# Modulated hybrid block: gated linear attention, convolution, spatial gating, feed-forward

A Trainium2 kernel in Tile, and a series of changes to it. Each change is traced through the code, then its result is given.

The kernel handles 17 tiles of 128 tokens in phases that hand data on through DRAM tiles such as `hT_d`, `ss_d` and `mix_d`. The first phase normalizes and modulates each tile, computes decays, chunk states and intra-chunk attention, and stores them. The second takes tile 0, then walks the others backwards, and writes the attention, convolution and spatial-gating parts of `mix_d`, with the convolution's taps interleaved as steps of a generator called `pending`. The last phases project `mix_d` with `w_out`, add the residual and run the feed-forward layers, with float32 products built by `mm3` from a high and a low part. Tile derives all semaphores from reads and writes of tiles; scratch comes from rotating slots such as `raw` (3), `xp` (3) and `cacc` (1), and matmul results from two groups of four PSUM banks.

## The inputs

The reference program's inputs, by name, type and shape:

~~~text
x_prompt: float32 [1, 128, 1024]
x_sample: float32 [1, 2048, 1024]
c: float32 [1, 1024]
state_gla: float32 [1, 1, 2, 4, 64, 128]
c_ctx: float32 [1024]
w_mod: float32 [1, 1024, 6144]
b_mod: float32 [1, 6144]
norm1_g: float32 [1, 1024]
w_in: float32 [1, 1024, 2592]
w_a_gate: float32 [1, 2, 16, 256]
b_a_gate: float32 [1, 2, 256]
a_norm_g: float32 [1, 128]
w_dw: float32 [1, 31, 1, 256]
b_ln_g: float32 [1, 256]
b_ln_b: float32 [1, 256]
c_ln_g: float32 [1, 256]
c_ln_b: float32 [1, 256]
w_s: float32 [1, 4, 128, 128]
b_s: float32 [1, 4, 128]
w_out: float32 [1, 1024, 1024]
norm2_g: float32 [1, 1024]
w_ff1: float32 [1, 1024, 4096]
w_ff2: float32 [1, 4096, 1024]
final_g: float32 [1024]
~~~

## The kernel

This version passes the check below.

~~~python
from contextlib import ExitStack
import concourse.bass as bass
import concourse.tile as tile
from concourse import mybir
from concourse.masks import make_identity
from concourse._compat import with_exitstack
F32 = mybir.dt.float32
F32R = mybir.dt.float32r
U32 = mybir.dt.uint32
AF = mybir.ActivationFunctionType
ALU = mybir.AluOpType
AX = mybir.AxisListType
PSUM = bass.MemoryType.PSUM
DRAM = bass.MemoryType.DRAM
P = 128
D = 1024
KD = D // P
NT = 17
NTOK = NT * P
H = 4
DK = 64
DV = 128
CH = 64
W_CONV = 31
PAD = W_CONV // 2
ROW = 64
DFF = 4096
EPS = 1e-6
C_LR = 1536
C_GLU = 1568
C_UV = 2080
GELU_A = 1.0 / 0.044715
GELU_S = 0.7978845608028654 * 0.044715
@with_exitstack
def tile_hybrid(
    ctx: ExitStack,
    tc: tile.TileContext,
    x_prompt, x_sample, c, state_gla, c_ctx, w_mod, b_mod, norm1_g, w_in,
    w_a_gate, b_a_gate, a_norm_g, w_dw, b_ln_g, b_ln_b, c_ln_g, c_ln_b,
    w_s, b_s, w_out, norm2_g, w_ff1, w_ff2, final_g,
    y_prompt, y_sample, new_state,
):
    nc = tc.nc
    V, S, G, T = nc.vector, nc.scalar, nc.gpsimd, nc.tensor
    ld = nc.sync
    st = nc.gpsimd
    def x_rows(t):
        return x_prompt[0] if t == 0 else x_sample[0, (t - 1) * P:t * P, :]
    def y_rows(t):
        return y_prompt[0] if t == 0 else y_sample[0, (t - 1) * P:t * P, :]
    def act(out, in_, func, scale=1.0, bias=0.0, **kw):
        S.activation(out=out, in_=in_, func=func, scale=scale, bias=bias, **kw)
    def stt(out, in0, scalar, in1, op0, op1):
        V.scalar_tensor_tensor(out=out, in0=in0, scalar=scalar, in1=in1, op0=op0, op1=op1)
    dram = ctx.enter_context(tc.tile_pool(name="dram", bufs=1, space=DRAM))
    hT_d = [dram.tile([P, 2, KD, P], F32R, name=f"hT_d{t}") for t in range(NT)]
    qd_d = [dram.tile([P, 512], F32, name=f"qd_d{t}") for t in range(NT)]
    oi_d = [dram.tile([P, 512], F32, name=f"oi_d{t}") for t in range(NT)]
    ss_d = [dram.tile([P, 512], F32, name=f"ss_d{n}") for n in range(2 * NT)]
    mix_d = [dram.tile([P, KD, P], F32, name=f"mix_d{t}") for t in range(NT)]
    x1_d = [dram.tile([P, D], F32, name=f"x1_d{t}") for t in range(NT)]
    mod_d = dram.tile([2, 4096], F32, name="mod_d")
    h2_d = [dram.tile([P, 2, KD, P], F32R, name=f"h2_d{t}") for t in range(NT)]
    const = ctx.enter_context(tc.tile_pool(name="const", bufs=1))
    ident = const.tile([P, P], F32, name="ident")
    make_identity(nc, ident)
    dec = const.tile([P, NT, H, 2], F32, name="dec")
    mhalf = const.tile([P, H], F32, name="mhalf")
    V.memset(mhalf, -0.5)
    S.preload_act_table_set("natural_log_exp_and_others")
    rawp = ctx.enter_context(tc.tile_pool(name="rawp", bufs=1))
    psp = ctx.enter_context(tc.tile_pool(name="psp", bufs=4, space=PSUM))
    def raw():
        return rawp.tile([P, D], F32, tag="raw", name="raw", bufs=3)
    def xp_tile():
        return rawp.tile([P, 1536], F32, tag="xp", name="xp", bufs=3)
    def cacc():
        return rawp.tile([P, D], F32, tag="cacc", name="cacc", bufs=1)
    def zbank():
        return psp.tile([P, 512], F32, tag="z", name="z", bufs=4)
    def gbank():
        return psp.tile([P, 512], F32, tag="g", name="g", bufs=4)
    def rstd_of(out, ss, n, eps=EPS):
        V.tensor_scalar(out, ss, 1.0 / n, eps, op0=ALU.mult, op1=ALU.add)
        G.tensor_tensor(out=out, in0=out, in1=mhalf[:, 0:out.shape[-1]], op=ALU.pow)
    def gelu2(out, ps, tmp):
        act(tmp, ps, AF.Square)
        stt(tmp, tmp, GELU_A, ps, ALU.add, ALU.mult)
        act(tmp, tmp, AF.Tanh, scale=GELU_S)
        stt(out, tmp, 1.0, ps, ALU.add, ALU.mult)
    def fm_cols(pool, vec, n, name):
        t_ = pool.tile([P, n], F32, name=name)
        ld.dma_start(out=t_, in_=vec.rearrange("(k p) -> p k", p=P), allow_slow_non_contiguous=True)
        return t_
    def split(hi, lo, src):
        S.copy(out=hi, in_=src)
        V.tensor_tensor(out=lo, in0=src, in1=hi.bitcast(F32), op=ALU.subtract)
    def mm3(ps, lh, ll, rh, rl, first, last):
        T.matmul(ps, lh, rh, start=first, stop=False)
        T.matmul(ps, lh, rl, start=False, stop=False)
        T.matmul(ps, ll, rh, start=False, stop=last)
    with ExitStack() as p1:
        wp = p1.enter_context(tc.tile_pool(name="wp1", bufs=1))
        cp = p1.enter_context(tc.tile_pool(name="cp1", bufs=1))
        sb = p1.enter_context(tc.tile_pool(name="sb1", bufs=2))
        cs = cp.tile([16, P], F32, name="cs")
        ld.dma_start(out=cs[0:8], in_=c_ctx.rearrange("(k p) -> k p", p=P))
        ld.dma_start(out=cs[8:16], in_=c[0].rearrange("(k p) -> k p", p=P))
        sg0 = cp.tile([16, P], F32, name="sg0")
        act(sg0, cs, AF.Abs)
        act(sg0, sg0, AF.Exp, scale=-1.0)
        act(sg0, sg0, AF.Ln, bias=1.0)
        stt(sg0, cs, 0.0, sg0, ALU.min, ALU.subtract)
        act(sg0, sg0, AF.Exp)
        V.tensor_tensor(out=sg0, in0=sg0, in1=cs, op=ALU.mult)
        pc = gbank()
        T.transpose(pc[:, 0:16], sg0, ident[0:16, 0:16])
        sc = cp.tile([P, 2, KD], F32, name="sc")
        V.tensor_copy(out=sc.rearrange("p c k -> p (c k)"), in_=pc[:, 0:16])
        def prep_load(t):
            xt = xp_tile()[:, 0:D]
            ld.dma_start(out=xt, in_=x_rows(t))
            xn = xp_tile()[:, 0:D]
            ssq = sb.tile([P, 1], F32, name="ssq", bufs=4)
            act(xn, xt, AF.Square, accum_out=ssq)
            rstd_of(ssq, ssq, D)
            V.tensor_scalar(xn, xt, ssq, None, op0=ALU.mult)
            return xn
        xn0 = prep_load(0)
        bm = cp.tile([2, 2 * D], F32, name="bm")
        ld.dma_start(out=bm, in_=b_mod[0:1, 0:2 * D].broadcast_to([2, 2 * D]))
        g1 = fm_cols(cp, norm1_g[0], KD, "g1")
        pm = [zbank() for _ in range(4)]
        for k in range(KD):
            for hf_ in range(2):
                wm = raw()
                ld.dma_start(out=wm, in_=w_mod[0, k * P:(k + 1) * P, hf_ * D:(hf_ + 1) * D])
                for q in range(2):
                    T.matmul(pm[2 * hf_ + q][0:2, :], sc[:, :, k], wm[:, q * 512:(q + 1) * 512],
                             start=k == 0, stop=k == KD - 1)
        for q in range(4):
            V.tensor_tensor(out=bm[:, q * 512:(q + 1) * 512], in0=pm[q][0:2, :], in1=bm[:, q * 512:(q + 1) * 512],
                            op=ALU.add)
        pc = gbank()
        for o in range(16):
            T.transpose(pc[:, 2 * o:2 * o + 2], bm[:, o * P:(o + 1) * P], ident[0:2, 0:2])
        sh1 = cp.tile([P, 2, KD], F32, name="sh1")
        s1 = cp.tile([P, 2, KD], F32, name="s1")
        pcv = pc[:, 0:32].rearrange("p (a k c) -> p a c k", a=2, c=2)
        V.tensor_copy(out=sh1, in_=pcv[:, 0])
        for cd in range(2):
            stt(s1[:, cd, :], pcv[:, 1, cd, :], 1.0, g1, ALU.add, ALU.mult)
        wh, wl = [], []
        rlr = cp.tile([P, KD, 32], F32, name="rlr")
        ld.dma_start(out=rlr, in_=w_in[0, :, C_LR:C_LR + 32].rearrange("(k p) n -> p k n", p=P))
        for k in range(KD):
            rw = raw()
            ld.dma_start(out=rw, in_=w_in[0, k * P:(k + 1) * P, 0:D])
            a_h = wp.tile([P, 1056], F32R, name=f"wh{k}")
            a_l = wp.tile([P, 1056], F32R, name=f"wl{k}")
            split(a_h[:, 0:768], a_l[:, 0:768], rw[:, 0:768])
            split(a_h[:, 784:1040], a_l[:, 784:1040], rw[:, 768:1024])
            for i, o in ((0, 768), (1, 1040)):
                split(a_h[:, o:o + 16], a_l[:, o:o + 16], rlr[:, k, i * 16:(i + 1) * 16])
            wh.append(a_h)
            wl.append(a_l)
        wg = cp.tile([P, H, 2, DK], F32R, name="wg")
        wgf = sb.tile([P, H, 2, DK], F32, name="la")
        V.memset(wgf, 0.0)
        for base in (0, 32, 64):
            for z in range(2):
                ld.dma_start(out=wgf[base + 16 * z:base + 16 * (z + 1), :, z, :],
                             in_=w_a_gate[0, z].rearrange("r (h k) -> r h k", h=H))
        for z in range(2):
            ld.dma_start(out=wgf[96:97, :, z, :], in_=b_a_gate[0, z:z + 1].rearrange("o (h k) -> o h k", h=H))
            ld.dma_start(out=wgf[97:98, :, z, :], in_=b_a_gate[0, z:z + 1].rearrange("o (h k) -> o h k", h=H))
        wgh = sb.tile([P, H, 2, DK], F32R, name="la")
        S.copy(out=wgh, in_=wgf)
        V.tensor_tensor(out=wg, in0=wgf, in1=wgh.bitcast(F32), op=ALU.subtract)
        S.copy(out=wg[0:64], in_=wgh[0:64].bitcast(F32))
        S.copy(out=wg[96:97], in_=wgh[96:97].bitcast(F32))
        tri = [cp.tile([P, P], F32, name=f"tri{z}") for z in range(2)]
        msk = [cp.tile([P, H, CH], F32, name=f"msk{z}") for z in range(2)]
        for z in range(2):
            G.memset(tri[z], 1.0 / 16.0)
            sgn = 1 if z == 0 else -1
            G.affine_select(out=tri[z], in_=tri[z], pattern=[[sgn, P]], compare_op=ALU.is_ge,
                            fill=0.0, base=0, channel_multiplier=-sgn)
            G.memset(tri[z][0:64, 64:128], 0.0)
            G.memset(tri[z][64:128, 0:64], 0.0)
            for h in range(H):
                V.tensor_copy(out=msk[z][0:64, h, :], in_=tri[z][0:64, 0:64])
                V.tensor_copy(out=msk[z][64:128, h, :], in_=tri[z][64:128, 64:128])
        NB = 2
        lrT = [cp.tile([P, P], F32R, name=f"lrT{i}") for i in range(NB)]
        atm = [[cp.tile([P, H, CH], F32, name=f"atm{z}{i}") for i in range(NB)] for z in range(2)]
        abd = [cp.tile([P, H, P], F32, name=f"abd{i}") for i in range(NB)]
        for i in range(NB):
            V.memset(lrT[i][96:98, :].bitcast(F32), 1.0)
            for z in range(2):
                G.memset(atm[z][i], 0.0)
            G.memset(abd[i], 0.0)
        oneh = cp.tile([P, 2, 2], F32, name="oneh")
        V.memset(oneh, 0.0)
        V.memset(oneh[:, 0, 0:1], 1.0)
        V.memset(oneh[:, 1, 1:2], 1.0)
        macc = [None]
        def mod_half(b, half):
            c0 = 2 * D + b * 512
            if half == 0:
                macc[0] = cacc().rearrange("p (c n) -> p c n", c=2)
            acc = macc[0]
            for kq in range(2):
                k0 = half * 4 + kq * 2
                wm = raw().rearrange("p (k n) -> p k n", k=2)
                ld.dma_start(out=wm, in_=w_mod[0, k0 * P:(k0 + 2) * P, c0:c0 + 512]
                             .rearrange("(k p) n -> p k n", p=P))
                for kk in range(2):
                    k = k0 + kk
                    for cd in range(2):
                        if k == 0:
                            V.tensor_scalar(acc[:, cd, :], wm[:, kk, :], sc[:, cd, k:k + 1], None, op0=ALU.mult)
                        else:
                            stt(acc[:, cd, :], wm[:, kk, :], sc[:, cd, k:k + 1], acc[:, cd, :], ALU.mult, ALU.add)
            if half == 1:
                pr = gbank()
                for cd in range(2):
                    T.matmul(pr[0:2, :], oneh[:, cd, :], acc[:, cd, :], start=cd == 0, stop=cd == 1)
                br = sb.tile([2, 512], F32, name="br", bufs=1)
                ld.dma_start(out=br, in_=b_mod[0:1, c0:c0 + 512].broadcast_to([2, 512]))
                V.tensor_tensor(out=br, in0=pr[0:2, :], in1=br, op=ALU.add)
                st.dma_start(out=mod_d[:, b * 512:(b + 1) * 512], in_=br)
        def new_ss():
            return sb.tile([P, 512], F32, name="ss", bufs=4)
        s_cur = new_ss()
        V.memset(s_cur[0:64, :], 0.0)
        s_prev = None
        ctx_b = None
        def prep(t, xn):
            cd = 0 if t == 0 else 1
            hf = sb.tile([P, KD, P], F32, name="hf", bufs=1)
            hT = sb.tile([P, 2, KD, P], F32R, name="hT", bufs=3)
            for kh in range(2):
                pt = gbank()
                for kk in range(4):
                    k = kh * 4 + kk
                    T.transpose(pt[:, kk * P:(kk + 1) * P], xn[:, k * P:(k + 1) * P], ident)
                for kk in range(4):
                    k = kh * 4 + kk
                    act(hf[:, k, :], pt[:, kk * P:(kk + 1) * P], AF.Identity, scale=s1[:, cd, k:k + 1],
                        bias=sh1[:, cd, k:k + 1])
                ks = slice(kh * 4, kh * 4 + 4)
                split(hT[:, 0, ks], hT[:, 1, ks], hf[:, ks])
            st.dma_start(out=hT_d[t], in_=hT)
            return hT
        hT_next = prep(0, xn0)
        for t in range(NT):
            hT = hT_next
            if t + 1 < NT:
                hT_next = prep(t + 1, prep_load(t + 1))
            i = t % NB
            pz = zbank()
            for k in range(KD):
                mm3(pz, hT[:, 0, k], hT[:, 1, k], wh[k][:, 0:512], wl[k][:, 0:512], k == 0, k == KD - 1)
            qk = sb.tile([P, 2, H, 2, DK], F32, name="qk", bufs=1)
            for a in range(2):
                src = pz[:, a * 256:(a + 1) * 256].rearrange("p (h k) -> p h k", h=H).unsqueeze(2) \
                    .broadcast_to([P, H, 2, DK])
                if a == 0:
                    S.mul(qk[:, 0], src, DK ** -0.5)
                else:
                    S.copy(out=qk[:, 1], in_=src)
            plr = [zbank() for _ in range(2)]
            for half in range(2):
                w0 = 512 + half * 272
                for k in range(KD):
                    mm3(plr[half][:, 0:272], hT[:, 0, k], hT[:, 1, k], wh[k][:, w0:w0 + 272], wl[k][:, w0:w0 + 272],
                        k == 0, k == KD - 1)
            lr = sb.tile([P, 32], F32, name="lr")
            v_sb = sb.tile([P, 512], F32, name="v_sb", bufs=2)
            for half in range(2):
                V.tensor_copy(out=lr[:, half * 16:(half + 1) * 16], in_=plr[half][:, 256:272])
                S.copy(out=v_sb[:, half * 256:(half + 1) * 256], in_=plr[half][:, 0:256])
            pt = gbank()
            T.transpose(pt[0:32, 0:P], lr, ident)
            lt = lrT[i]
            S.copy(out=lt[0:32, :], in_=pt[0:32, 0:P])
            V.tensor_tensor(out=lt[32:64, :], in0=pt[0:32, 0:P], in1=lt[0:32, :].bitcast(F32), op=ALU.subtract)
            S.copy(out=lt[64:96, :], in_=lt[0:32, :].bitcast(F32))
            pl = gbank()
            T.matmul(pl, lt[0:98, :], wg[0:98].rearrange("p h z k -> p (h z k)"), start=True, stop=True)
            la = sb.tile([P, H, 2, DK], F32, name="la")
            laf = la.rearrange("p h z k -> p (h z k)")
            act(laf, pl, AF.Abs)
            act(laf, laf, AF.Exp, scale=-1.0)
            act(laf, laf, AF.Ln, bias=1.0)
            stt(laf, pl, 0.0, laf, ALU.min, ALU.subtract)
            pb = gbank()
            pbv = pb.rearrange("p (h t) -> p h t", h=H)
            for h in range(H):
                for z in range(2):
                    T.matmul(pbv[z * 64:(z + 1) * 64, h, :], la[:, h, z, :], tri[z], start=True, stop=True)
            qd = sb.tile([P, H, P], F32, name="qd", bufs=2)
            kd = sb.tile([P, H, P], F32, name="kd", bufs=2)
            ke = sb.tile([P, H, P], F32, name="ke", bufs=1)
            bl = sb.tile([P, H, 2], F32, name="bl")
            pbc = pb.rearrange("p (h c t) -> p h c t", h=H, c=2)
            V.tensor_copy(out=bl[0:64], in_=pbc[0:64, :, :, CH - 1])
            V.tensor_copy(out=bl[64:128], in_=pbc[64:128, :, :, 0])
            act(kd, pbv, AF.Exp, scale=-1.0)
            act(qd, pbv, AF.Exp)
            V.tensor_tensor(out=ke.rearrange("p h (c t) -> p (h c) t", c=2),
                            in0=bl.rearrange("p h c -> p (h c)").unsqueeze(2).broadcast_to([P, 8, CH]),
                            in1=pb.rearrange("p (a t) -> p a t", a=8), op=ALU.subtract)
            act(dec[:, t], bl, AF.Exp)
            act(ke, ke, AF.Exp)
            pq = [gbank().rearrange("p (h t) -> p h t", h=H) for _ in range(2)]
            for a in (1, 0):
                for h in range(H):
                    T.transpose(pq[a][:, h, :], qk[:, a, h].rearrange("p z k -> p (z k)"), ident)
            V.tensor_tensor(out=kd, in0=kd, in1=pq[1], op=ALU.mult)
            V.tensor_tensor(out=qd, in0=qd, in1=pq[0], op=ALU.mult)
            V.tensor_tensor(out=ke, in0=ke, in1=pq[1], op=ALU.mult)
            st.dma_start(out=qd_d[t], in_=qd.rearrange("p h t -> p (h t)"))
            for z in range(2):
                pa = gbank().rearrange("p (h t) -> p h t", t=CH)
                zz = slice(z * 64, (z + 1) * 64)
                for h in range(H):
                    for cc in range(2):
                        cs_ = slice(cc * CH, (cc + 1) * CH)
                        T.matmul(pa[cs_, h, :], kd[zz, h, cs_], qd[zz, h, cs_], start=True, stop=True)
                V.copy_predicated(atm[z][i], msk[z].bitcast(U32), pa[:, 0:H, :])
            for cc in range(2):
                cs_ = slice(cc * CH, (cc + 1) * CH)
                G.tensor_tensor(out=abd[i][cs_, :, cs_], in0=atm[0][i][cs_], in1=atm[1][i][cs_], op=ALU.add)
            pk = gbank()
            for h in range(H):
                T.transpose(pk[:, h * P:(h + 1) * P], ke[:, h, :], ident)
            kT = sb.tile([P, 512], F32, name="kT", bufs=1)
            S.copy(out=kT, in_=pk)
            for cc in range(2):
                cs_ = slice(cc * CH, (cc + 1) * CH)
                pd = gbank()
                for h in range(H):
                    hs = slice(h * P, (h + 1) * P)
                    T.matmul(pd[:, hs], kT[cs_, hs], v_sb[cs_, hs], start=True, stop=True)
                n = 2 * t + cc
                nxt = new_ss()
                for h in range(H):
                    hs = slice(h * P, (h + 1) * P)
                    stt(nxt[0:64, hs], s_cur[0:64, hs], dec[0:64, t, h, cc:cc + 1], pd[0:64, hs], ALU.mult, ALU.add)
                if n == 0:
                    ctx_b = sb.tile([P, 512], F32, name="ctxb", bufs=1)
                    S.copy(out=ctx_b[64:128, :], in_=pd[64:128, :])
                elif n != 2:
                    S.copy(out=s_prev[64:128, :], in_=pd[64:128, :])
                    st.dma_start(out=ss_d[n - 1], in_=s_prev)
                if n == 1:
                    for h in range(H):
                        hs = slice(h * P, (h + 1) * P)
                        stt(ctx_b[64:128, hs], s_prev[64:128, hs], dec[64:128, 0, h, 0:1], ctx_b[64:128, hs],
                            ALU.mult, ALU.add)
                    st.dma_start(out=new_state[0, 0, 1].rearrange("h k v -> k h v"),
                                 in_=ctx_b[64:128, :].rearrange("k (h v) -> k h v", h=H))
                    st.dma_start(out=new_state[0, 0, 0].rearrange("h k v -> k h v"),
                                 in_=nxt[0:64, :].rearrange("k (h v) -> k h v", h=H))
                    V.memset(s_cur[64:128, :], 0.0)
                    st.dma_start(out=ss_d[1], in_=s_cur)
                    s_cur = new_ss()
                    ld.dma_start(out=s_cur[0:64, :].rearrange("k (h v) -> k h v", h=H),
                                 in_=state_gla[0, 0, 0].rearrange("h k v -> k h v"))
                elif n == 2 * NT - 1:
                    ld.dma_start(out=s_cur[64:128, :].rearrange("k (h v) -> k h v", h=H),
                                 in_=state_gla[0, 0, 1].rearrange("h k v -> k h v"))
                    st.dma_start(out=ss_d[n], in_=s_cur)
                else:
                    s_prev = s_cur
                    s_cur = nxt
            po = gbank()
            for h in range(H):
                T.matmul(po[:, h * DV:(h + 1) * DV], abd[i][:, h, :], v_sb[:, h * DV:(h + 1) * DV],
                         start=True, stop=True)
            oi = sb.tile([P, 512], F32, name="oi", bufs=1)
            S.copy(out=oi, in_=po)
            st.dma_start(out=oi_d[t], in_=oi)
            if t >= 1:
                mod_half((t - 1) // 2, (t - 1) % 2)
    with ExitStack() as p2:
        wa = p2.enter_context(tc.tile_pool(name="wp2a", bufs=1))
        wb = p2.enter_context(tc.tile_pool(name="wp2b", bufs=1))
        cp = p2.enter_context(tc.tile_pool(name="cp2", bufs=1))
        sb = p2.enter_context(tc.tile_pool(name="sb2", bufs=2))
        wh, wl, gh, gl = [], [], [], []
        for k in range(KD):
            rw = raw()
            ld.dma_start(out=rw, in_=w_in[0, k * P:(k + 1) * P, C_GLU:C_GLU + D])
            a_h = wa.tile([P, D], F32R, name=f"wh2{k}")
            a_l = wa.tile([P, D], F32R, name=f"wl2{k}")
            split(a_h, a_l, rw)
            wh.append(a_h)
            wl.append(a_l)
        for k in range(0, KD, 2):
            rw = raw().rearrange("p (k n) -> p k n", k=2)
            ld.dma_start(out=rw, in_=w_in[0, k * P:(k + 2) * P, D:D + 512].rearrange("(k p) n -> p k n", p=P))
            a_h = wb.tile([P, 2, 512], F32R, name=f"gh{k}")
            a_l = wb.tile([P, 2, 512], F32R, name=f"gl{k}")
            split(a_h, a_l, rw)
            gh += [a_h[:, 0], a_h[:, 1]]
            gl += [a_l[:, 0], a_l[:, 1]]
        ang = fm_cols(cp, a_norm_g[0], 1, "ang")
        blg = fm_cols(cp, b_ln_g[0], 2, "blg")
        blb = fm_cols(cp, b_ln_b[0], 2, "blb")
        clg = fm_cols(cp, c_ln_g[0], 2, "clg")
        for v_ in (ang, blg, blb, clg):
            V.tensor_scalar(v_, v_, 0.5, None, op0=ALU.mult)
        wdr = cp.tile([W_CONV, 256], F32, name="wdr")
        ld.dma_start(out=wdr, in_=w_dw[0, :, 0, :])
        wd = cp.tile([P, 2, W_CONV], F32, name="wd")
        for ct in range(2):
            pt = gbank()
            T.transpose(pt[:, 0:W_CONV], wdr[:, ct * P:(ct + 1) * P], ident[0:W_CONV, 0:W_CONV])
            V.tensor_scalar(wd[:, ct, :], pt[:, 0:W_CONV], 0.5, None, op0=ALU.mult)
        wsr = sb.tile([P, H, P], F32, name="sg")
        ld.dma_start(out=wsr, in_=w_s[0].rearrange("h p q -> p h q"))
        wsT = cp.tile([P, H, P], F32, name="wsT")
        pt = gbank()
        for h in range(H):
            T.transpose(pt[:, h * P:(h + 1) * P], wsr[:, h, :], ident)
        V.tensor_copy(out=wsT.rearrange("p h q -> p (h q)"), in_=pt)
        cbr = sb.tile([P, 256], F32, name="cbr", bufs=1)
        ld.dma_start(out=cbr, in_=c_ln_b[0:1, :].broadcast_to([P, 256]))
        bsr = cp.tile([1, H, P], F32, name="bsr")
        ld.dma_start(out=bsr, in_=b_s[0:1])
        one1 = cp.tile([1, 64], F32, name="one1")
        V.memset(one1, 1.0)
        tcn = cp.tile([P, 2, P], F32, name="tcn")
        pt = gbank()
        for h in range(H):
            o_ = pt[(h % 2) * 64:(h % 2 + 1) * 64, (h // 2) * P:(h // 2 + 1) * P]
            T.matmul(o_, cbr[:, h * 64:(h + 1) * 64], wsT[:, h, :], start=True, stop=False)
            T.matmul(o_, one1, bsr[:, h, :], start=False, stop=True)
        V.tensor_scalar(tcn.rearrange("p a b -> p (a b)"), pt[:, 0:256], 0.5, None, op0=ALU.mult)
        def layer_norm_stats(in_, eps):
            bst = sb.tile([P, 6], F32, name="bst", bufs=4)
            V.bn_stats(bst, in_)
            mv = sb.tile([P, 2], F32, name="mv", bufs=4)
            V.bn_aggr(mv, bst)
            rstd_of(mv[:, 1:2], mv[:, 1:2], 1, eps)
            return mv
        class Conv:
            def __init__(self, tiles):
                self.tiles = tiles
                self.rw = P if tiles[0] == 0 else ROW
                self.nr = len(tiles) * P // self.rw
                n = 2 * self.nr * (self.rw + 2 * PAD)
                self.xp = xp_tile()[:, 0:n].rearrange("p (c r w) -> p c r w", c=2, r=self.nr)
                for ct in range(2):
                    G.memset(self.xp[:, ct, :, 0:PAD], 0.0)
                    G.memset(self.xp[:, ct, :, PAD + self.rw:], 0.0)
            def put(self, t, src):
                r = self.tiles.index(t) * P // self.rw
                n = P // self.rw
                for ct in range(2):
                    S.copy(out=self.xp[:, ct, r:r + n, PAD:PAD + self.rw],
                           in_=src[:, ct * P:(ct + 1) * P].rearrange("p (r w) -> p r w", r=n))
            def steps(self):
                nt = len(self.tiles) * P
                self.acc = cacc().rearrange("p (c n) -> p c n", c=2)
                def tap(ct, w):
                    o_ = self.acc[:, ct, 0:nt].rearrange("p (r w) -> p r w", r=self.nr)
                    i_ = self.xp[:, ct, :, w:w + self.rw]
                    if w == 0:
                        V.tensor_scalar(o_, i_, wd[:, ct, 0:1], None, op0=ALU.mult)
                    else:
                        stt(o_, i_, wd[:, ct, w:w + 1], o_, ALU.mult, ALU.add)
                def norm(j):
                    t = self.tiles[j]
                    js = slice(j * P, (j + 1) * P)
                    pc = gbank()
                    for ct in range(2):
                        T.transpose(pc[:, ct * P:(ct + 1) * P], self.acc[:, ct, js], ident)
                    mv = layer_norm_stats(pc[:, 0:256], EPS)
                    yb = sb.tile([P, 256], F32, name="yb")
                    V.tensor_scalar(yb, pc[:, 0:256], mv[:, 0:1], mv[:, 1:2], op0=ALU.subtract, op1=ALU.mult)
                    pc = gbank()
                    for ct in range(2):
                        T.transpose(pc[:, ct * P:(ct + 1) * P], yb[:, ct * P:(ct + 1) * P], ident)
                    ob = sb.tile([P, 2, P], F32, name="ob")
                    th = sb.tile([P, 2, P], F32, name="th", bufs=1)
                    for ct in range(2):
                        p_ = pc[:, ct * P:(ct + 1) * P]
                        act(th[:, ct, :], p_, AF.Tanh, scale=blg[:, ct:ct + 1], bias=blb[:, ct:ct + 1])
                        act(ob[:, ct, :], p_, AF.Identity, scale=blg[:, ct:ct + 1], bias=blb[:, ct:ct + 1])
                    stt(ob, th, 1.0, ob, ALU.add, ALU.mult)
                    st.dma_start(out=mix_d[t][:, 4:6, :], in_=ob)
                for w in range(W_CONV):
                    for ct in range(2):
                        yield lambda ct=ct, w=w: tap(ct, w)
                for j in range(len(self.tiles)):
                    yield lambda j=j: norm(j)
        def run(steps, n):
            for _ in range(n):
                f = next(steps, None)
                if f is None:
                    return
                f()
        cgroups = [[0], [13, 14, 15, 16], [9, 10, 11, 12], [5, 6, 7, 8], [2, 3, 4], [1]]
        order = [0] + list(range(NT - 1, 0, -1))
        conv = None
        pending = iter(())
        r_next = None
        for t in order:
            hT = sb.tile([P, 2, KD, P], F32R, name="hT2", bufs=3)
            st.dma_start(out=hT, in_=hT_d[t])
            if conv is None or t not in conv.tiles:
                conv = Conv([g for g in cgroups if t in g][0])
            pz = zbank()
            for k in range(KD):
                mm3(pz, hT[:, 0, k], hT[:, 1, k], wh[k][:, 0:512], wl[k][:, 0:512], k == 0, k == KD - 1)
            ag = sb.tile([P, 256], F32, name="ag")
            act(ag, pz[:, 256:512], AF.Tanh, scale=0.5)
            stt(ag, ag, 1.0, pz[:, 0:256], ALU.add, ALU.mult)
            pt = gbank()
            for ct in range(2):
                T.transpose(pt[:, ct * P:(ct + 1) * P], ag[:, ct * P:(ct + 1) * P], ident)
            conv.put(t, pt)
            run(pending, 6)
            pz = zbank()
            for k in range(KD):
                mm3(pz, hT[:, 0, k], hT[:, 1, k], wh[k][:, 512:1024], wl[k][:, 512:1024], k == 0, k == KD - 1)
            uv = sb.tile([P, 512], F32, name="uv")
            gelu2(uv, pz, uv)
            mv = layer_norm_stats(uv[:, 256:512], 4 * EPS)
            V.tensor_scalar(uv[:, 256:512], uv[:, 256:512], mv[:, 0:1], mv[:, 1:2],
                            op0=ALU.subtract, op1=ALU.mult)
            pg = gbank()
            for h in range(H):
                T.matmul(pg[(h % 2) * 64:(h % 2 + 1) * 64, (h // 2) * P:(h // 2 + 1) * P],
                         uv[:, 256 + h * 64:256 + (h + 1) * 64], wsT[:, h, :], start=True, stop=True)
            pu = gbank()
            for ct in range(2):
                T.transpose(pu[:, ct * P:(ct + 1) * P], uv[:, ct * P:(ct + 1) * P], ident)
            oc = sb.tile([P, 2, P], F32, name="oc")
            for ct in range(2):
                stt(oc[:, ct, :], pg[:, ct * P:(ct + 1) * P], clg[:, ct:ct + 1], tcn[:, ct, :], ALU.mult, ALU.add)
            V.tensor_tensor(out=oc, in0=oc, in1=pu[:, 0:256].rearrange("p (c n) -> p c n", c=2), op=ALU.mult)
            st.dma_start(out=mix_d[t][:, 6:8, :], in_=oc)
            run(pending, 6)
            pz = zbank()
            for k in range(KD):
                mm3(pz, hT[:, 0, k], hT[:, 1, k], gh[k], gl[k], k == 0, k == KD - 1)
            sg = sb.tile([P, 512], F32, name="sg")
            act(sg, pz, AF.Tanh, scale=0.5)
            stt(sg, sg, 1.0, pz, ALU.add, ALU.mult)
            qd = sb.tile([P, H, P], F32, name="qd2")
            ld.dma_start(out=qd.rearrange("p h t -> p (h t)"), in_=qd_d[t])
            oi = sb.tile([P, 512], F32, name="oi2")
            ld.dma_start(out=oi, in_=oi_d[t])
            po = gbank()
            for cc in (1, 0):
                n = 2 * t + cc
                r = sb.tile([P, 512], F32, name="r", bufs=4)
                ld.dma_start(out=r, in_=ss_d[n])
                if t > 0:
                    if r_next is not None:
                        tn, cn = (n + 1) // 2, (n + 1) % 2
                        for h in range(H):
                            hs = slice(h * P, (h + 1) * P)
                            stt(r[64:128, hs], r_next[64:128, hs], dec[64:128, tn, h, cn:cn + 1], r[64:128, hs],
                                ALU.mult, ALU.add)
                    r_next = r
                cs_ = slice(cc * CH, (cc + 1) * CH)
                for h in range(H):
                    hs = slice(h * P, (h + 1) * P)
                    T.matmul(po[cs_, hs], qd[:, h, cs_], r[:, hs], start=True, stop=True)
            V.tensor_tensor(out=oi, in0=oi, in1=po, op=ALU.add)
            osq = sb.tile([P, 512], F32, name="osq", bufs=1)
            s4 = sb.tile([P, H], F32, name="s4")
            act(osq, oi, AF.Square)
            V.tensor_reduce(out=s4, in_=osq.rearrange("p (h v) -> p h v", h=H), axis=AX.X, op=ALU.add)
            rstd_of(s4, s4, DV)
            for h in range(H):
                hs = slice(h * P, (h + 1) * P)
                stt(oi[:, hs], oi[:, hs], s4[:, h:h + 1], sg[:, hs], ALU.mult, ALU.mult)
            pt = gbank()
            for h in range(H):
                T.transpose(pt[:, h * P:(h + 1) * P], oi[:, h * P:(h + 1) * P], ident)
            oa = sb.tile([P, 512], F32, name="oa", bufs=1)
            S.mul(oa, pt, ang[:, 0:1])
            st.dma_start(out=mix_d[t][:, 0:4, :], in_=oa.rearrange("p (h t) -> p h t", h=H))
            run(pending, 6)
            if t == conv.tiles[0]:
                run(pending, 100)
                pending = conv.steps()
        run(pending, 100)
    GA, GB = list(range(16, 7, -1)), list(range(7, -1, -1))
    BLK = 3 * P
    NF = DFF // P
    CF = 2
    WB = 14
    wp = ctx.enter_context(tc.tile_pool(name="wp3", bufs=1))
    hp = ctx.enter_context(tc.tile_pool(name="hp", bufs=1))
    yp = ctx.enter_context(tc.tile_pool(name="yp", bufs=1))
    def wtile():
        return wp.tile([P, D], F32R, tag="w", name="w", bufs=WB)
    def ytile(dt=F32):
        return yp.tile([P, D], dt, tag="y", name="y", bufs=9)
    def h2_block():
        return [hp.tile([P, KD, BLK], F32R, tag=f"h2{a}", name=f"h2{a}", bufs=3) for a in range(2)]
    def g2row(dst, cd):
        ld.dma_start(out=dst, in_=mod_d[cd:cd + 1, 3 * D:4 * D].broadcast_to([P, D]))
    h2 = {}
    with ExitStack() as p3:
        sb = p3.enter_context(tc.tile_pool(name="sb3", bufs=2))
        wh, wl = [], []
        for k in range(KD):
            rw = raw()
            ld.dma_start(out=rw, in_=w_out[0, k * P:(k + 1) * P, :])
            a_h = wtile()
            a_l = wtile() if k < KD - 2 else ytile(F32R)
            split(a_h, a_l, rw)
            wh.append(a_h)
            wl.append(a_l)
        g1r = cacc()
        ld.dma_start(out=g1r, in_=mod_d[1:2, 0:D].broadcast_to([P, D]))
        g2 = fm_cols(sb, norm2_g[0], KD, "g2")
        sh2 = sb.tile([P, 2, KD], F32, name="sh2", bufs=1)
        s2 = sb.tile([P, 2, KD], F32, name="s2", bufs=1)
        for cd in range(2):
            ld.dma_start(out=sh2[:, cd, :], in_=mod_d[cd, D:2 * D].rearrange("(k p) -> p k", p=P),
                         allow_slow_non_contiguous=True)
            ld.dma_start(out=s2[:, cd, :], in_=mod_d[cd, 2 * D:3 * D].rearrange("(k p) -> p k", p=P),
                         allow_slow_non_contiguous=True)
            stt(s2[:, cd, :], s2[:, cd, :], 1.0, g2, ALU.add, ALU.mult)
        for grp in (GA, GB):
            for j, t in enumerate(grp):
                cd = 0 if t == 0 else 1
                if t == 0:
                    g1r = cacc()
                    ld.dma_start(out=g1r, in_=mod_d[0:1, 0:D].broadcast_to([P, D]))
                mt = xp_tile()[:, 0:D]
                ld.dma_start(out=mt, in_=mix_d[t].rearrange("p k t -> p (k t)"))
                mh, ml = ytile(F32R), ytile(F32R)
                split(mh, ml, mt)
                x1 = xp_tile()[:, 0:D]
                ld.dma_start(out=x1, in_=x_rows(t))
                tmp = ytile()
                for half in range(2):
                    fs = slice(half * 512, (half + 1) * 512)
                    pz = zbank()
                    for k in range(KD):
                        ks = slice(k * P, (k + 1) * P)
                        mm3(pz, mh[:, ks], ml[:, ks], wh[k][:, fs], wl[k][:, fs], k == 0, k == KD - 1)
                    V.tensor_tensor(out=tmp[:, fs], in0=pz, in1=g1r[:, fs], op=ALU.mult)
                    V.tensor_tensor(out=x1[:, fs], in0=tmp[:, fs], in1=x1[:, fs], op=ALU.add)
                st.dma_start(out=x1_d[t], in_=x1)
                ssq = sb.tile([P, 1], F32, name="ssq3", bufs=2)
                act(tmp, x1, AF.Square, accum_out=ssq)
                rstd_of(ssq, ssq, D)
                V.tensor_scalar(tmp, x1, ssq, None, op0=ALU.mult)
                hf = ytile().rearrange("p (k t) -> p k t", k=KD)
                for kq in range(2):
                    pt = gbank()
                    for kk in range(4):
                        k = kq * 4 + kk
                        T.transpose(pt[:, kk * P:(kk + 1) * P], tmp[:, k * P:(k + 1) * P], ident)
                    for kk in range(4):
                        k = kq * 4 + kk
                        act(hf[:, k, :], pt[:, kk * P:(kk + 1) * P], AF.Identity, scale=s2[:, cd, k:k + 1],
                            bias=sh2[:, cd, k:k + 1])
                if grp is GA:
                    if j % 3 == 0:
                        h2[0, j // 3] = h2_block()
                    b_ = h2[0, j // 3]
                    js = slice(j % 3 * P, (j % 3 + 1) * P)
                    split(b_[0][:, :, js], b_[1][:, :, js], hf)
                else:
                    hs2 = [ytile(F32R).rearrange("p (k t) -> p k t", k=KD) for _ in range(2)]
                    split(hs2[0], hs2[1], hf)
                    for a in range(2):
                        st.dma_start(out=h2_d[t][:, a], in_=hs2[a])
    sb = ctx.enter_context(tc.tile_pool(name="sb4", bufs=2))
    def epilogue(t, y):
        cd = 0 if t == 0 else 1
        if rows["cd"] != cd:
            rows["g2"] = cacc()
            g2row(rows["g2"], cd)
            rows["cd"] = cd
        x1 = raw()
        ld.dma_start(out=x1, in_=x1_d[t])
        V.tensor_tensor(out=y, in0=y, in1=rows["g2"], op=ALU.mult)
        V.tensor_tensor(out=x1, in0=x1, in1=y, op=ALU.add)
        ssq = sb.tile([P, 1], F32, name="ssq4", bufs=4)
        act(y, x1, AF.Square, accum_out=ssq)
        rstd_of(ssq, ssq, D)
        stt(y, x1, ssq, fgr, ALU.mult, ALU.mult)
        st.dma_start(out=y_rows(t), in_=y)
    rows = {"cd": None, "g2": None}
    fgr = sb.tile([P, D], F32, name="fgr", bufs=1)
    ld.dma_start(out=fgr, in_=final_g.unsqueeze(0).broadcast_to([P, D]))
    ya = {}
    def ff1(gi, grp, b, nt, w1):
        ft = xp_tile().bitcast(F32R).rearrange("p (f a n) -> p f a n", f=CF, a=2)
        n = nt * P
        for ff in range(CF):
            pf = zbank()
            for k in range(KD):
                ks = slice(k * P, (k + 1) * P)
                mm3(pf[:, 0:n], w1[ff][0][:, ks], w1[ff][1][:, ks], h2[gi, b][0][:, k, 0:n], h2[gi, b][1][:, k, 0:n],
                    k == 0, k == KD - 1)
            rl = sb.tile([P, BLK], F32, name="rl", bufs=2)
            act(rl[:, 0:n], pf[:, 0:n], AF.Relu)
            V.tensor_tensor(out=rl[:, 0:n], in0=rl[:, 0:n], in1=rl[:, 0:n], op=ALU.mult)
            split(ft[:, ff, 0, 0:n], ft[:, ff, 1, 0:n], rl[:, 0:n])
        return ft
    def ff2(gi, grp, b, nt, ft, w2, first, last):
        for jj in range(nt):
            j = b * 3 + jj
            js = slice(jj * P, (jj + 1) * P)
            if first:
                ya[gi, j] = ytile()
            y = ya[gi, j]
            for half in range(2):
                hs = slice(half * 512, (half + 1) * 512)
                py = gbank()
                for ff in range(CF):
                    mm3(py, ft[:, ff, 0, js], ft[:, ff, 1, js], w2[ff][0][:, hs], w2[ff][1][:, hs],
                        ff == 0, ff == CF - 1)
                if first:
                    V.tensor_copy(out=y[:, hs], in_=py)
                else:
                    V.tensor_tensor(out=y[:, hs], in0=py, in1=y[:, hs], op=ALU.add)
            if last:
                epilogue(grp[j], y)
    prev = None
    for gi, grp in enumerate((GA, GB)):
        nblk = (len(grp) + 2) // 3
        for fc in range(NF // CF):
            w1, w2 = [], []
            for ff in range(CF):
                f = fc * CF + ff
                rw = raw()
                ld.dma_start(out=rw.rearrange("p (k n) -> p k n", k=KD),
                             in_=w_ff1[0, :, f * P:(f + 1) * P].rearrange("(k p) n -> p k n", p=P))
                w1.append((wtile(), wtile()))
                split(w1[-1][0], w1[-1][1], rw)
            for ff in range(CF):
                f = fc * CF + ff
                rw = raw()
                ld.dma_start(out=rw, in_=w_ff2[0, f * P:(f + 1) * P, :])
                w2.append((wtile(), wtile()))
                split(w2[-1][0], w2[-1][1], rw)
            for b in range(nblk):
                nt = min(3, len(grp) - 3 * b)
                if gi == 1 and fc == 0:
                    h2[1, b] = h2_block()
                    for jj in range(nt):
                        for a in range(2):
                            st.dma_start(out=h2[1, b][a][:, :, jj * P:(jj + 1) * P], in_=h2_d[grp[3 * b + jj]][:, a])
                ft = ff1(gi, grp, b, nt, w1)
                if prev is not None:
                    ff2(*prev)
                prev = (gi, grp, b, nt, ft, w2, fc == 0, fc == NF // CF - 1)
    ff2(*prev)
_INS = ['x_prompt', 'x_sample', 'c', 'state_gla', 'c_ctx', 'w_mod', 'b_mod', 'norm1_g', 'w_in',
        'w_a_gate', 'b_a_gate', 'a_norm_g', 'w_dw', 'b_ln_g', 'b_ln_b', 'c_ln_g', 'c_ln_b',
        'w_s', 'b_s', 'w_out', 'norm2_g', 'w_ff1', 'w_ff2', 'final_g']
_OUTS = [((1, 128, 1024), 'float32'), ((1, 2048, 1024), 'float32'), ((1, 1, 2, 4, 64, 128), 'float32')]
def kernel(**inputs):
    import numpy as _np
    import concourse.bacc as _bacc
    import concourse.tile as _tile
    from concourse import mybir as _mybir
    from concourse.bass_utils import run_bass_kernel_spmd as _run
    nc = _bacc.Bacc("TRN2", target_bir_lowering=False, num_devices=1)
    arrays, args = {}, []
    for name in _INS:
        a = _np.ascontiguousarray(inputs[name])
        arrays[f"in_{name}_dram"] = a
        args.append(nc.dram_tensor(f"in_{name}_dram", a.shape, _mybir.dt.from_np(a.dtype), kind="ExternalInput").ap())
    for i, (shape, dtype) in enumerate(_OUTS):
        dt = _mybir.dt.from_np(_np.dtype(dtype))
        args.append(nc.dram_tensor(f"out_{i}_dram", shape, dt, kind="ExternalOutput").ap())
    with _tile.TileContext(nc) as tc:
        tile_hybrid(tc, *args)
    r = _run(nc, [arrays], core_ids=[0])
    return tuple(r.results[0][f"out_{i}_dram"] for i in range(len(_OUTS)))
~~~

## The check

Each version is built for the chip and then run in the instruction-level simulator with its race detector on. The run must end, and the outputs must be finite and agree with the reference within bounds. A version can fail by a data race (a PSUM bank conflict among them), a semaphore race, a deadlock, NaN or inf, wrong values, a read of memory that it has not written, or a refusal by the build. The simulator fills memory that was never written with NaN and refuses most reads of bytes that still belong to an earlier tile. Tile gives a tile its slot at its first write; tiles of one tag take their slots in the order in which the code first writes them, while other ready work may be reordered; a deadlock over slots is found when the kernel is built.

## Change 1, to the kernel above

~~~diff
--- before.py
+++ after.py
@@ -1,3 +1,4 @@
+import itertools
 from contextlib import ExitStack
 import concourse.bass as bass
 import concourse.tile as tile
@@ -408,14 +409,14 @@
             gh += [a_h[:, 0], a_h[:, 1]]
             gl += [a_l[:, 0], a_l[:, 1]]
         ang = fm_cols(cp, a_norm_g[0], 1, "ang")
-        blg = fm_cols(cp, b_ln_g[0], 2, "blg")
-        blb = fm_cols(cp, b_ln_b[0], 2, "blb")
+        blg = fm_cols(const, b_ln_g[0], 2, "blg")
+        blb = fm_cols(const, b_ln_b[0], 2, "blb")
         clg = fm_cols(cp, c_ln_g[0], 2, "clg")
         for v_ in (ang, blg, blb, clg):
             V.tensor_scalar(v_, v_, 0.5, None, op0=ALU.mult)
         wdr = cp.tile([W_CONV, 256], F32, name="wdr")
         ld.dma_start(out=wdr, in_=w_dw[0, :, 0, :])
-        wd = cp.tile([P, 2, W_CONV], F32, name="wd")
+        wd = const.tile([P, 2, W_CONV], F32, name="wd")
         for ct in range(2):
             pt = gbank()
             T.transpose(pt[:, 0:W_CONV], wdr[:, ct * P:(ct + 1) * P], ident[0:W_CONV, 0:W_CONV])
@@ -440,13 +441,14 @@
             T.matmul(o_, cbr[:, h * 64:(h + 1) * 64], wsT[:, h, :], start=True, stop=False)
             T.matmul(o_, one1, bsr[:, h, :], start=False, stop=True)
         V.tensor_scalar(tcn.rearrange("p a b -> p (a b)"), pt[:, 0:256], 0.5, None, op0=ALU.mult)
-        def layer_norm_stats(in_, eps):
-            bst = sb.tile([P, 6], F32, name="bst", bufs=4)
+        def normalize(out, in_, eps):
+            bst = const.tile([P, 6], F32, name="bst", bufs=4)
             V.bn_stats(bst, in_)
-            mv = sb.tile([P, 2], F32, name="mv", bufs=4)
-            V.bn_aggr(mv, bst)
+            mv = const.tile([P, 3], F32, name="mv", bufs=4)
+            V.bn_aggr(mv[:, 0:2], bst)
             rstd_of(mv[:, 1:2], mv[:, 1:2], 1, eps)
-            return mv
+            stt(mv[:, 2:3], mv[:, 0:1], -1.0, mv[:, 1:2], ALU.mult, ALU.mult)
+            act(out, in_, AF.Identity, scale=mv[:, 1:2], bias=mv[:, 2:3])
         class Conv:
             def __init__(self, tiles):
                 self.tiles = tiles
@@ -479,9 +481,9 @@
                     pc = gbank()
                     for ct in range(2):
                         T.transpose(pc[:, ct * P:(ct + 1) * P], self.acc[:, ct, js], ident)
-                    mv = layer_norm_stats(pc[:, 0:256], EPS)
-                    yb = sb.tile([P, 256], F32, name="yb")
-                    V.tensor_scalar(yb, pc[:, 0:256], mv[:, 0:1], mv[:, 1:2], op0=ALU.subtract, op1=ALU.mult)
+                    tmp = raw()
+                    yb = tmp[:, 0:256]
+                    normalize(yb, pc[:, 0:256], EPS)
                     pc = gbank()
                     for ct in range(2):
                         T.transpose(pc[:, ct * P:(ct + 1) * P], yb[:, ct * P:(ct + 1) * P], ident)
@@ -504,7 +506,7 @@
                 if f is None:
                     return
                 f()
-        cgroups = [[0], [13, 14, 15, 16], [9, 10, 11, 12], [5, 6, 7, 8], [2, 3, 4], [1]]
+        cgroups = [[0], [13, 14, 15, 16], [9, 10, 11, 12], [5, 6, 7, 8], [3, 4], [1, 2]]
         order = [0] + list(range(NT - 1, 0, -1))
         conv = None
         pending = iter(())
@@ -530,9 +532,7 @@
                 mm3(pz, hT[:, 0, k], hT[:, 1, k], wh[k][:, 512:1024], wl[k][:, 512:1024], k == 0, k == KD - 1)
             uv = sb.tile([P, 512], F32, name="uv")
             gelu2(uv, pz, uv)
-            mv = layer_norm_stats(uv[:, 256:512], 4 * EPS)
-            V.tensor_scalar(uv[:, 256:512], uv[:, 256:512], mv[:, 0:1], mv[:, 1:2],
-                            op0=ALU.subtract, op1=ALU.mult)
+            normalize(uv[:, 256:512], uv[:, 256:512], 4 * EPS)
             pg = gbank()
             for h in range(H):
                 T.matmul(pg[(h % 2) * 64:(h % 2 + 1) * 64, (h // 2) * P:(h // 2 + 1) * P],
@@ -590,9 +590,7 @@
             st.dma_start(out=mix_d[t][:, 0:4, :], in_=oa.rearrange("p (h t) -> p h t", h=H))
             run(pending, 6)
             if t == conv.tiles[0]:
-                run(pending, 100)
-                pending = conv.steps()
-        run(pending, 100)
+                pending = itertools.chain(pending, conv.steps())
     GA, GB = list(range(16, 7, -1)), list(range(7, -1, -1))
     BLK = 3 * P
     NF = DFF // P
@@ -605,6 +603,8 @@
         return wp.tile([P, D], F32R, tag="w", name="w", bufs=WB)
     def ytile(dt=F32):
         return yp.tile([P, D], dt, tag="y", name="y", bufs=9)
+    def xtile(dt=F32):
+        return sb.tile([P, D], dt, tag="ex", name="ex", bufs=2)
     def h2_block():
         return [hp.tile([P, KD, BLK], F32R, tag=f"h2{a}", name=f"h2{a}", bufs=3) for a in range(2)]
     def g2row(dst, cd):
@@ -638,11 +638,13 @@
                 if t == 0:
                     g1r = cacc()
                     ld.dma_start(out=g1r, in_=mod_d[0:1, 0:D].broadcast_to([P, D]))
-                mt = xp_tile()[:, 0:D]
+                if grp is GA and j < 8:
+                    run(pending, 20 if j < 7 else 1000)
+                mt = ytile()
                 ld.dma_start(out=mt, in_=mix_d[t].rearrange("p k t -> p (k t)"))
-                mh, ml = ytile(F32R), ytile(F32R)
+                mh, ml = xtile(F32R), xtile(F32R)
                 split(mh, ml, mt)
-                x1 = xp_tile()[:, 0:D]
+                x1 = ytile()
                 ld.dma_start(out=x1, in_=x_rows(t))
                 tmp = ytile()
                 for half in range(2):
@@ -658,7 +660,7 @@
                 act(tmp, x1, AF.Square, accum_out=ssq)
                 rstd_of(ssq, ssq, D)
                 V.tensor_scalar(tmp, x1, ssq, None, op0=ALU.mult)
-                hf = ytile().rearrange("p (k t) -> p k t", k=KD)
+                hf = tmp.rearrange("p (k t) -> p k t", k=KD)
                 for kq in range(2):
                     pt = gbank()
                     for kk in range(4):
~~~

The change chains convolution steps through `pending` into the output-projection loop, replaces `layer_norm_stats` with `normalize`, regroups the convolution tiles and reassigns scratch buffers. Two things are to be checked: whether `self.acc` and `g1r`, holders of the single `cacc` slot, can each finish without needing a later holder, and whether `hf`, sharing storage with `tmp`, overwrites each slice only after its transpose has read it.

`cacc` has `bufs=1`. From `[3, 4]` on, its first writes run: `self.acc` of `[3, 4]`, `g1r` from `mod_d[1:2, 0:D]`, `self.acc` of `[1, 2]`. That `g1r` is read up to `t` = 1, whose `mt` needs `mix_d` columns made from the `[1, 2]` accumulator, and that accumulator waits for the slot `g1r` holds: a circle. Slot waits are settled only when `TileContext` exits; pool space is claimed earlier, inside the call of `tile_hybrid`.

Each `kq` round transposes four slices of `tmp` into `pt`; the `act` calls then overwrite only those four. `hf` is safe.

After the tile loop 122 convolution steps remain, and `run(pending, 20 if j < 7 else 1000)` issues them inside `p3`. `norm` finds `sb` by closure, and `sb` now names `sb3`. So `sb3` holds the `ex` pair (8 KiB), two `ob` (2 KiB) and `th` (1 KiB): over 11 KiB. Beside it stand `rawp` 34, `wp3` 56, `hp` 72 and `yp` 36, together 198 KiB. That is 209 KiB before `const`; the Trainium skill's SBUF page gives about 208 usable. `sb3` cannot be placed.

Verdict: the build refuses it.

Result: the version was refused by the build.

~~~text
ValueError: Not enough space for pool "sb3" with 11.25 kb per partition, max_allocated=0 in MemoryType.SB. There was 8.21875 kb per partition left
  Pool allocated at kernel.py:614
  line 787, in kernel: tile_hybrid(tc, *args)
~~~

## Change 2, to the kernel above

~~~diff
--- before.py
+++ after.py
@@ -107,11 +107,9 @@
         ld.dma_start(out=cs[0:8], in_=c_ctx.rearrange("(k p) -> k p", p=P))
         ld.dma_start(out=cs[8:16], in_=c[0].rearrange("(k p) -> k p", p=P))
         sg0 = cp.tile([16, P], F32, name="sg0")
-        act(sg0, cs, AF.Abs)
-        act(sg0, sg0, AF.Exp, scale=-1.0)
-        act(sg0, sg0, AF.Ln, bias=1.0)
-        stt(sg0, cs, 0.0, sg0, ALU.min, ALU.subtract)
-        act(sg0, sg0, AF.Exp)
+        act(sg0, cs, AF.Tanh, scale=0.5)
+        S.preload_act_table_set("natural_log_exp_and_others")
+        V.tensor_scalar(sg0, sg0, 0.5, 0.5, op0=ALU.mult, op1=ALU.add)
         V.tensor_tensor(out=sg0, in0=sg0, in1=cs, op=ALU.mult)
         pc = gbank()
         T.transpose(pc[:, 0:16], sg0, ident[0:16, 0:16])
@@ -408,8 +406,8 @@
             gh += [a_h[:, 0], a_h[:, 1]]
             gl += [a_l[:, 0], a_l[:, 1]]
         ang = fm_cols(cp, a_norm_g[0], 1, "ang")
-        blg = fm_cols(cp, b_ln_g[0], 2, "blg")
-        blb = fm_cols(cp, b_ln_b[0], 2, "blb")
+        blg = fm_cols(const, b_ln_g[0], 2, "blg")
+        blb = fm_cols(const, b_ln_b[0], 2, "blb")
         clg = fm_cols(cp, c_ln_g[0], 2, "clg")
         for v_ in (ang, blg, blb, clg):
             V.tensor_scalar(v_, v_, 0.5, None, op0=ALU.mult)
~~~

The change computes the conditioning sigmoid from `AF.Tanh` with a following `preload_act_table_set`, and moves `blg` and `blb` from `cp` to `const`. Two things are to be checked: whether `sg0` holds the sigmoid of `cs` when it is multiplied by `cs`, and whether `blg` and `blb`, allocated from `const` after later pools have opened, keep their halved values through every read in `norm`.

`act(sg0, cs, AF.Tanh, scale=0.5)` writes tanh(cs/2) on all 16 rows, after both DMAs have filled `cs`. `V.tensor_scalar(sg0, sg0, 0.5, 0.5, ...)` turns it into 0.5·tanh(cs/2) + 0.5, which is exactly the sigmoid, and the product with `cs` follows. Each instruction reads the tile the one before wrote, so Tile orders all three. The Trainium skill's page "ScalarE: Activation LUTs" states that the back end puts a table load before every activation that needs one, so neither `Tanh` nor the later `Exp` and `Ln` meets a missing set.

`const` sits on `ctx` with `bufs=1`, and only `ident`, `dec` and `mhalf` share it, so no other tile takes the slots named `blg` and `blb`. Addresses are assigned at scheduling, so pools opened since do not close `const`, just as `cp1` and `sb1` do not close `wp1` in the kernel above; each tile adds 8 bytes per partition, padded to 32, and the fullest phase stays near 206 KiB. The `for v_` loop halves both once, before the tile loop issues any `norm`. `norm` only reads them, as `scale` and `bias`, and its last call lies inside `p2`. Both keep their values.

Verdict: it passes the check.

Result: the version passed the check.

## Change 3, on top of change 2

~~~diff
--- before.py
+++ after.py
@@ -1,3 +1,4 @@
+import itertools
 from contextlib import ExitStack
 import concourse.bass as bass
 import concourse.tile as tile
@@ -67,7 +68,6 @@
     dec = const.tile([P, NT, H, 2], F32, name="dec")
     mhalf = const.tile([P, H], F32, name="mhalf")
     V.memset(mhalf, -0.5)
-    S.preload_act_table_set("natural_log_exp_and_others")
     rawp = ctx.enter_context(tc.tile_pool(name="rawp", bufs=1))
     psp = ctx.enter_context(tc.tile_pool(name="psp", bufs=4, space=PSUM))
     def raw():
@@ -413,7 +413,7 @@
             V.tensor_scalar(v_, v_, 0.5, None, op0=ALU.mult)
         wdr = cp.tile([W_CONV, 256], F32, name="wdr")
         ld.dma_start(out=wdr, in_=w_dw[0, :, 0, :])
-        wd = cp.tile([P, 2, W_CONV], F32, name="wd")
+        wd = const.tile([P, 2, W_CONV], F32, name="wd")
         for ct in range(2):
             pt = gbank()
             T.transpose(pt[:, 0:W_CONV], wdr[:, ct * P:(ct + 1) * P], ident[0:W_CONV, 0:W_CONV])
@@ -438,13 +438,14 @@
             T.matmul(o_, cbr[:, h * 64:(h + 1) * 64], wsT[:, h, :], start=True, stop=False)
             T.matmul(o_, one1, bsr[:, h, :], start=False, stop=True)
         V.tensor_scalar(tcn.rearrange("p a b -> p (a b)"), pt[:, 0:256], 0.5, None, op0=ALU.mult)
-        def layer_norm_stats(in_, eps):
-            bst = sb.tile([P, 6], F32, name="bst", bufs=4)
+        def normalize(out, in_, eps):
+            bst = const.tile([P, 6], F32, name="bst", bufs=2)
             V.bn_stats(bst, in_)
-            mv = sb.tile([P, 2], F32, name="mv", bufs=4)
-            V.bn_aggr(mv, bst)
+            mv = const.tile([P, 3], F32, name="mv", bufs=2)
+            V.bn_aggr(mv[:, 0:2], bst)
             rstd_of(mv[:, 1:2], mv[:, 1:2], 1, eps)
-            return mv
+            stt(mv[:, 2:3], mv[:, 0:1], -1.0, mv[:, 1:2], ALU.mult, ALU.mult)
+            act(out, in_, AF.Identity, scale=mv[:, 1:2], bias=mv[:, 2:3])
         class Conv:
             def __init__(self, tiles):
                 self.tiles = tiles
@@ -477,9 +478,9 @@
                     pc = gbank()
                     for ct in range(2):
                         T.transpose(pc[:, ct * P:(ct + 1) * P], self.acc[:, ct, js], ident)
-                    mv = layer_norm_stats(pc[:, 0:256], EPS)
-                    yb = sb.tile([P, 256], F32, name="yb")
-                    V.tensor_scalar(yb, pc[:, 0:256], mv[:, 0:1], mv[:, 1:2], op0=ALU.subtract, op1=ALU.mult)
+                    tmp = raw()
+                    yb = tmp[:, 0:256]
+                    normalize(yb, pc[:, 0:256], EPS)
                     pc = gbank()
                     for ct in range(2):
                         T.transpose(pc[:, ct * P:(ct + 1) * P], yb[:, ct * P:(ct + 1) * P], ident)
@@ -502,7 +503,7 @@
                 if f is None:
                     return
                 f()
-        cgroups = [[0], [13, 14, 15, 16], [9, 10, 11, 12], [5, 6, 7, 8], [2, 3, 4], [1]]
+        cgroups = [[0], [13, 14, 15, 16], [9, 10, 11, 12], [5, 6, 7, 8], [3, 4], [1, 2]]
         order = [0] + list(range(NT - 1, 0, -1))
         conv = None
         pending = iter(())
@@ -528,9 +529,7 @@
                 mm3(pz, hT[:, 0, k], hT[:, 1, k], wh[k][:, 512:1024], wl[k][:, 512:1024], k == 0, k == KD - 1)
             uv = sb.tile([P, 512], F32, name="uv")
             gelu2(uv, pz, uv)
-            mv = layer_norm_stats(uv[:, 256:512], 4 * EPS)
-            V.tensor_scalar(uv[:, 256:512], uv[:, 256:512], mv[:, 0:1], mv[:, 1:2],
-                            op0=ALU.subtract, op1=ALU.mult)
+            normalize(uv[:, 256:512], uv[:, 256:512], 4 * EPS)
             pg = gbank()
             for h in range(H):
                 T.matmul(pg[(h % 2) * 64:(h % 2 + 1) * 64, (h // 2) * P:(h // 2 + 1) * P],
@@ -574,12 +573,14 @@
             V.tensor_tensor(out=oi, in0=oi, in1=po, op=ALU.add)
             osq = sb.tile([P, 512], F32, name="osq", bufs=1)
             s4 = sb.tile([P, H], F32, name="s4")
-            act(osq, oi, AF.Square)
-            V.tensor_reduce(out=s4, in_=osq.rearrange("p (h v) -> p h v", h=H), axis=AX.X, op=ALU.add)
+            for h in range(H):
+                hs = slice(h * P, (h + 1) * P)
+                act(osq[:, hs], oi[:, hs], AF.Square, accum_out=s4[:, h:h + 1])
             rstd_of(s4, s4, DV)
             for h in range(H):
                 hs = slice(h * P, (h + 1) * P)
-                stt(oi[:, hs], oi[:, hs], s4[:, h:h + 1], sg[:, hs], ALU.mult, ALU.mult)
+                S.mul(osq[:, hs], oi[:, hs], s4[:, h:h + 1])
+            V.tensor_tensor(out=oi, in0=osq, in1=sg, op=ALU.mult)
             pt = gbank()
             for h in range(H):
                 T.transpose(pt[:, h * P:(h + 1) * P], oi[:, h * P:(h + 1) * P], ident)
@@ -588,9 +589,7 @@
             st.dma_start(out=mix_d[t][:, 0:4, :], in_=oa.rearrange("p (h t) -> p h t", h=H))
             run(pending, 6)
             if t == conv.tiles[0]:
-                run(pending, 100)
-                pending = conv.steps()
-        run(pending, 100)
+                pending = itertools.chain(pending, conv.steps())
     GA, GB = list(range(16, 7, -1)), list(range(7, -1, -1))
     BLK = 3 * P
     NF = DFF // P
@@ -603,6 +602,8 @@
         return wp.tile([P, D], F32R, tag="w", name="w", bufs=WB)
     def ytile(dt=F32):
         return yp.tile([P, D], dt, tag="y", name="y", bufs=9)
+    def xtile(dt=F32):
+        return sb.tile([P, D], dt, tag="ex", name="ex", bufs=2)
     def h2_block():
         return [hp.tile([P, KD, BLK], F32R, tag=f"h2{a}", name=f"h2{a}", bufs=3) for a in range(2)]
     def g2row(dst, cd):
~~~

The change chains convolution steps through `pending`, replaces `layer_norm_stats` with `normalize`, regroups the convolution tiles, moves head sums and scaling to the scalar engine, and drops the first table preload. Two things are to be checked: whether each `s4` column holds its own head's sum of squares before `rstd_of`, and whether every step from `conv.steps()` is issued before `mix_d` is loaded into `mt`.

Each `act(osq[:, hs], oi[:, hs], AF.Square, accum_out=s4[:, h:h + 1])` sums one head's 128 columns into its own column of `s4`. `rstd_of(s4, s4, DV)` reads all four columns, so Tile holds it behind the four writers. The head sums are right.

`run(pending, 6)` stands three times per tile, so up to 18 steps are issued each turn. Groups of four tiles have 62 taps and 4 norms, 66 steps, and four turns offer 72; the groups up to `[9, 10, 11, 12]` drain. The 66 steps of `[5, 6, 7, 8]` are chained at `t` = 5. Tiles 4 and 3 issue 36, leaving 30; then `[3, 4]` adds 64. Tiles 2 and 1 issue 36: those 30 and six taps. So 58 remain, and `[1, 2]` adds 64 more.

The diff removes `run(pending, 100)` after the loop, and no later line runs `pending`. These 122 steps, with the norms of tiles 4 to 1, are never issued. `mix_d[t][:, 4:6, :]`, a quarter of each tile, stays unwritten, and `mt` loads the whole of `mix_d[t]`. In `GB`, after 7, 6 and 5, the load for `t` = 4 brings in the NaN fill.

Verdict: it produces NaN or inf.

Result: the version produced NaN or inf.

~~~text
NonfiniteError: mix_d4_146 has 32768 nan elements, 25%
~~~

## Change 4, on top of change 2

~~~diff
--- before.py
+++ after.py
@@ -1,3 +1,4 @@
+import itertools
 from contextlib import ExitStack
 import concourse.bass as bass
 import concourse.tile as tile
@@ -67,7 +68,6 @@
     dec = const.tile([P, NT, H, 2], F32, name="dec")
     mhalf = const.tile([P, H], F32, name="mhalf")
     V.memset(mhalf, -0.5)
-    S.preload_act_table_set("natural_log_exp_and_others")
     rawp = ctx.enter_context(tc.tile_pool(name="rawp", bufs=1))
     psp = ctx.enter_context(tc.tile_pool(name="psp", bufs=4, space=PSUM))
     def raw():
@@ -413,7 +413,7 @@
             V.tensor_scalar(v_, v_, 0.5, None, op0=ALU.mult)
         wdr = cp.tile([W_CONV, 256], F32, name="wdr")
         ld.dma_start(out=wdr, in_=w_dw[0, :, 0, :])
-        wd = cp.tile([P, 2, W_CONV], F32, name="wd")
+        wd = const.tile([P, 2, W_CONV], F32, name="wd")
         for ct in range(2):
             pt = gbank()
             T.transpose(pt[:, 0:W_CONV], wdr[:, ct * P:(ct + 1) * P], ident[0:W_CONV, 0:W_CONV])
@@ -438,13 +438,14 @@
             T.matmul(o_, cbr[:, h * 64:(h + 1) * 64], wsT[:, h, :], start=True, stop=False)
             T.matmul(o_, one1, bsr[:, h, :], start=False, stop=True)
         V.tensor_scalar(tcn.rearrange("p a b -> p (a b)"), pt[:, 0:256], 0.5, None, op0=ALU.mult)
-        def layer_norm_stats(in_, eps):
-            bst = sb.tile([P, 6], F32, name="bst", bufs=4)
+        def normalize(out, in_, eps):
+            bst = const.tile([P, 6], F32, name="bst", bufs=4)
             V.bn_stats(bst, in_)
-            mv = sb.tile([P, 2], F32, name="mv", bufs=4)
-            V.bn_aggr(mv, bst)
+            mv = const.tile([P, 3], F32, name="mv", bufs=4)
+            V.bn_aggr(mv[:, 0:2], bst)
             rstd_of(mv[:, 1:2], mv[:, 1:2], 1, eps)
-            return mv
+            stt(mv[:, 2:3], mv[:, 0:1], -1.0, mv[:, 1:2], ALU.mult, ALU.mult)
+            act(out, in_, AF.Identity, scale=mv[:, 1:2], bias=mv[:, 2:3])
         class Conv:
             def __init__(self, tiles):
                 self.tiles = tiles
@@ -477,9 +478,9 @@
                     pc = gbank()
                     for ct in range(2):
                         T.transpose(pc[:, ct * P:(ct + 1) * P], self.acc[:, ct, js], ident)
-                    mv = layer_norm_stats(pc[:, 0:256], EPS)
-                    yb = sb.tile([P, 256], F32, name="yb")
-                    V.tensor_scalar(yb, pc[:, 0:256], mv[:, 0:1], mv[:, 1:2], op0=ALU.subtract, op1=ALU.mult)
+                    tmp = raw()
+                    yb = tmp[:, 0:256]
+                    normalize(yb, pc[:, 0:256], EPS)
                     pc = gbank()
                     for ct in range(2):
                         T.transpose(pc[:, ct * P:(ct + 1) * P], yb[:, ct * P:(ct + 1) * P], ident)
@@ -502,7 +503,7 @@
                 if f is None:
                     return
                 f()
-        cgroups = [[0], [13, 14, 15, 16], [9, 10, 11, 12], [5, 6, 7, 8], [2, 3, 4], [1]]
+        cgroups = [[0], [13, 14, 15, 16], [9, 10, 11, 12], [5, 6, 7, 8], [3, 4], [1, 2]]
         order = [0] + list(range(NT - 1, 0, -1))
         conv = None
         pending = iter(())
@@ -528,9 +529,7 @@
                 mm3(pz, hT[:, 0, k], hT[:, 1, k], wh[k][:, 512:1024], wl[k][:, 512:1024], k == 0, k == KD - 1)
             uv = sb.tile([P, 512], F32, name="uv")
             gelu2(uv, pz, uv)
-            mv = layer_norm_stats(uv[:, 256:512], 4 * EPS)
-            V.tensor_scalar(uv[:, 256:512], uv[:, 256:512], mv[:, 0:1], mv[:, 1:2],
-                            op0=ALU.subtract, op1=ALU.mult)
+            normalize(uv[:, 256:512], uv[:, 256:512], 4 * EPS)
             pg = gbank()
             for h in range(H):
                 T.matmul(pg[(h % 2) * 64:(h % 2 + 1) * 64, (h // 2) * P:(h // 2 + 1) * P],
@@ -574,12 +573,14 @@
             V.tensor_tensor(out=oi, in0=oi, in1=po, op=ALU.add)
             osq = sb.tile([P, 512], F32, name="osq", bufs=1)
             s4 = sb.tile([P, H], F32, name="s4")
-            act(osq, oi, AF.Square)
-            V.tensor_reduce(out=s4, in_=osq.rearrange("p (h v) -> p h v", h=H), axis=AX.X, op=ALU.add)
+            for h in range(H):
+                hs = slice(h * P, (h + 1) * P)
+                act(osq[:, hs], oi[:, hs], AF.Square, accum_out=s4[:, h:h + 1])
             rstd_of(s4, s4, DV)
             for h in range(H):
                 hs = slice(h * P, (h + 1) * P)
-                stt(oi[:, hs], oi[:, hs], s4[:, h:h + 1], sg[:, hs], ALU.mult, ALU.mult)
+                S.mul(osq[:, hs], oi[:, hs], s4[:, h:h + 1])
+            V.tensor_tensor(out=oi, in0=osq, in1=sg, op=ALU.mult)
             pt = gbank()
             for h in range(H):
                 T.transpose(pt[:, h * P:(h + 1) * P], oi[:, h * P:(h + 1) * P], ident)
~~~

The change replaces `layer_norm_stats` with `normalize`, takes `yb` from `raw()`, regroups the convolution tiles, moves head sums and scaling to the scalar engine, and drops the first table preload. Two things are to be checked: whether `mv[:, 2:3]` holds minus mean times reciprocal deviation when `act` reads it, and whether the new `cgroups` lets every tile's convolution steps run before its `mix_d` is loaded.

`V.bn_aggr(mv[:, 0:2], bst)` writes mean and variance; `rstd_of` replaces column 1 with (variance + eps)^-0.5, first on the vector engine, then by `ALU.pow` on GpSimd. `stt(mv[:, 2:3], mv[:, 0:1], -1.0, mv[:, 1:2], ALU.mult, ALU.mult)` reads both columns, and `act` reads columns 1 and 2; Tile orders each reader behind its writer across the engines. `Identity` then gives in·rstd − mean·rstd, the normalized value. `mv` and `bst` rotate through four slots, and `yb` keeps its `raw` slot until its transposes have read it.

The new groups `[3, 4]` and `[1, 2]` have 62 taps and 2 norms, 64 steps each. Rows are 64 wide with their own padding, so regrouping mixes no rows, and four rows need 752 of the 1536 `xp` columns. At `t` = 3, `run(pending, 100)` issues the 30 steps left of `[5, 6, 7, 8]`. Tiles 2 and 1 issue 36 of `[3, 4]`, and the drain at `t` = 1 the other 28. The `run(pending, 100)` after the loop issues all 64 of `[1, 2]`. Every store to `mix_d` is therefore traced before `mt` loads it.

Verdict: it passes the check.

Result: the version passed the check.
